# Transformer block with pooling mixer, neighbourhood attention and squared-ReLU MLP

A Trainium2 kernel in Tile, and a series of changes to it. Each change is traced through the code, then its result is given.

The kernel normalises 1024 tokens, transposes them on TensorE and splits every matmul operand into a high and a low part, so that `three` adds three products into one PSUM bank. Bias tables are built once in a `tb` pool and stored in the DRAM tiles `di` and `df`, from which `load_bias` reads them per head. The attention loop walks 64 tiles through `scores`, `softmax`, `turned`, `values` and `gathered` in a software pipeline, while `pump` advances a generator that projects later heads, pool groups and half of the output product on TensorE. Query, key and pool projection weights come in pairs from `load_w`, and `loaded()` hands them out in the order of `cols`. SBUF and PSUM tiles share slots by tag, and semaphores derived from each tile's access history order the engines and the DMAs.

## The reference

~~~python
import jax, jax.numpy as jnp
from jax import lax
import numpy as np
D_MODEL = 1024
BATCH = 1
SEQ = 1024
DEPTH = 1
MIX_WIDTH = D_MODEL
POOL_WIDTH = MIX_WIDTH // 2
POOL_WINDOWS = (2, 4, 8, 16)
N_POOL_GROUPS = len(POOL_WINDOWS)
POOL_GROUP = POOL_WIDTH // N_POOL_GROUPS
NA_WIDTH = MIX_WIDTH - POOL_WIDTH
NA_HEAD_DIM = 64
NA_HEADS = NA_WIDTH // NA_HEAD_DIM
GRID_W = 64
WIN_ROWS = 8
WIN_COLS = 16
COL_BLOCK = 16
COL_BAND = 2 * WIN_COLS
N_COL_BLOCKS = GRID_W // COL_BLOCK
D_FF = 4 * D_MODEL
IN_WIDTH = POOL_WIDTH + 3 * NA_WIDTH
EPS = 1e-6
kernel_name = "hybrid_pool_neighbourhood_attn_block"
def rmsnorm(x, g):
    x32 = x.astype(jnp.float32)
    y = x32 * lax.rsqrt(jnp.mean(jnp.square(x32), axis=-1, keepdims=True) + EPS)
    return y.astype(x.dtype) * g
def pool_mixer(u, w_pool, pool_scale):
    B, T, _ = u.shape
    u32 = u.astype(jnp.float32)
    cs = jnp.concatenate([jnp.zeros((B, 1, POOL_WIDTH), jnp.float32),
                          jnp.cumsum(u32, axis=1)], axis=1)
    t = jnp.arange(T)
    outs = []
    for gi, w in enumerate(POOL_WINDOWS):
        sl = slice(gi * POOL_GROUP, (gi + 1) * POOL_GROUP)
        lo = jnp.clip(t - w // 2, 0, T)
        hi = jnp.clip(t - w // 2 + w, 0, T)
        cs_g = cs[:, :, sl]
        win_sum = jnp.take(cs_g, hi, axis=1) - jnp.take(cs_g, lo, axis=1)
        mean = win_sum / (hi - lo).astype(jnp.float32)[None, :, None]
        outs.append(mean - u32[:, :, sl])
    pooled = jnp.stack(outs, axis=2).astype(u.dtype)
    mixed = jnp.einsum('btgc,gcd->btgd', pooled, w_pool)
    return mixed.reshape(B, T, POOL_WIDTH) * pool_scale
def neighbourhood_attention(q, k, v, rpb):
    B, T, H, dh = q.shape
    rows = T // GRID_W
    kr = min(WIN_ROWS, rows)
    scale = dh ** -0.5
    def to_grid(a):
        return a.reshape(B, rows, GRID_W, H, dh).transpose(0, 3, 1, 2, 4)
    q_g, k_g, v_g = to_grid(q), to_grid(k), to_grid(v)
    cols = np.arange(GRID_W)
    c0 = np.clip(cols - WIN_COLS // 2, 0, GRID_W - WIN_COLS)
    band_start = np.clip(np.arange(N_COL_BLOCKS) * COL_BLOCK - WIN_COLS // 2, 0, GRID_W - COL_BAND)
    key_cols = band_start[:, None] + np.arange(COL_BAND)
    q_cols = (np.arange(N_COL_BLOCKS) * COL_BLOCK)[:, None] + np.arange(COL_BLOCK)
    qc0 = c0[q_cols][:, :, None]
    kc = key_cols[:, None, :]
    col_ok = (kc >= qc0) & (kc < qc0 + WIN_COLS)
    dc_idx = np.clip(kc - q_cols[:, :, None] + WIN_COLS - 1, 0, 2 * WIN_COLS - 2)
    bias_c = rpb[:, :, dc_idx]
    col_ok_b = jnp.asarray(col_ok)[:, :, None, :]
    def row_block(r):
        r0 = jnp.clip(r - kr // 2, 0, rows - kr)
        k_rows = lax.dynamic_slice_in_dim(k_g, r0, kr, axis=2)
        v_rows = lax.dynamic_slice_in_dim(v_g, r0, kr, axis=2)
        k_band = jnp.take(k_rows, key_cols, axis=3)
        v_band = jnp.take(v_rows, key_cols, axis=3)
        q_row = lax.dynamic_index_in_dim(q_g, r, axis=2, keepdims=False)
        q_row = q_row.reshape(B, H, N_COL_BLOCKS, COL_BLOCK, dh)
        s = jnp.einsum('bhjqd,bhijkd->bhjqik', q_row, k_band).astype(jnp.float32) * scale
        dr_idx = r0 + jnp.arange(kr) - r + (WIN_ROWS - 1)
        bias = jnp.take(bias_c, dr_idx, axis=1).transpose(0, 2, 3, 1, 4)
        s = s + bias[None].astype(jnp.float32)
        s = jnp.where(col_ok_b, s, -jnp.inf)
        p = jax.nn.softmax(s.reshape(B, H, N_COL_BLOCKS, COL_BLOCK, kr * COL_BAND), axis=-1)
        p = p.reshape(B, H, N_COL_BLOCKS, COL_BLOCK, kr, COL_BAND).astype(v.dtype)
        o = jnp.einsum('bhjqik,bhijkd->bhjqd', p, v_band)
        return o.reshape(B, H, GRID_W, dh)
    out = lax.map(row_block, jnp.arange(rows))
    return out.transpose(1, 0, 3, 2, 4).reshape(B, T, H * dh)
def setup_inputs(seed: int = 0) -> dict:
    key = jax.random.key(seed)
    ks = jax.random.split(key, 12)
    f32 = jnp.float32
    x = jax.random.normal(ks[0], (BATCH, SEQ, D_MODEL), f32)
    norm_mix_g = 1.0 + 0.02 * jax.random.normal(ks[1], (DEPTH, D_MODEL), f32)
    w_in = jax.random.normal(ks[2], (DEPTH, D_MODEL, IN_WIDTH), f32) * D_MODEL ** -0.5
    w_pool = jax.random.normal(ks[3], (DEPTH, N_POOL_GROUPS, POOL_GROUP, POOL_GROUP), f32) * POOL_GROUP ** -0.5
    pool_scale = 1.0 + 0.1 * jax.random.normal(ks[4], (DEPTH, POOL_WIDTH), f32)
    rpb = 0.5 * jax.random.normal(ks[5], (DEPTH, NA_HEADS, 2 * WIN_ROWS - 1, 2 * WIN_COLS - 1), f32)
    w_out = jax.random.normal(ks[6], (DEPTH, MIX_WIDTH, D_MODEL), f32) * MIX_WIDTH ** -0.5
    norm_mlp_g = 1.0 + 0.02 * jax.random.normal(ks[7], (DEPTH, D_MODEL), f32)
    w_up = jax.random.normal(ks[8], (DEPTH, D_MODEL, D_FF), f32) * D_MODEL ** -0.5
    w_down = jax.random.normal(ks[9], (DEPTH, D_FF, D_MODEL), f32) * D_FF ** -0.5
    final_g = 1.0 + 0.02 * jax.random.normal(ks[10], (D_MODEL,), f32)
    return {"x": x, "norm_mix_g": norm_mix_g, "w_in": w_in, "w_pool": w_pool,
            "pool_scale": pool_scale, "rpb": rpb, "w_out": w_out,
            "norm_mlp_g": norm_mlp_g, "w_up": w_up, "w_down": w_down,
            "final_g": final_g}
def reference(x, norm_mix_g, w_in, w_pool, pool_scale, rpb, w_out,
              norm_mlp_g, w_up, w_down, final_g):
    B, T, _ = x.shape
    for l in range(DEPTH):
        h = rmsnorm(x, norm_mix_g[l])
        proj = h @ w_in[l]
        u = proj[..., :POOL_WIDTH]
        q, k, v = jnp.split(proj[..., POOL_WIDTH:], 3, axis=-1)
        q = q.reshape(B, T, NA_HEADS, NA_HEAD_DIM)
        k = k.reshape(B, T, NA_HEADS, NA_HEAD_DIM)
        v = v.reshape(B, T, NA_HEADS, NA_HEAD_DIM)
        a = pool_mixer(u, w_pool[l], pool_scale[l])
        b = neighbourhood_attention(q, k, v, rpb[l])
        x = x + jnp.concatenate([a, b], axis=-1) @ w_out[l]
        h = rmsnorm(x, norm_mlp_g[l])
        x = x + jnp.square(jax.nn.relu(h @ w_up[l])) @ w_down[l]
    return rmsnorm(x, final_g)
_drawn_inputs = setup_inputs
def setup_inputs(seed=0):
    import zlib
    import numpy as np
    out = dict(_drawn_inputs(seed))
    spreads = {}
    factors = {'norm_mix_g': 4.407, 'norm_mlp_g': 3.445, 'final_g': 2.916}
    for name, (base, spread) in spreads.items():
        noise = np.random.default_rng([zlib.crc32(name.encode()), seed]).standard_normal(out[name].shape)
        drawn = base * np.exp(spread * noise) if base else spread * noise
        out[name] = __import__('jax').numpy.asarray(drawn.astype(out[name].dtype))
    for name, factor in factors.items():
        out[name] = (out[name] * factor).astype(out[name].dtype)
    return out
~~~

## The kernel

This version passes the check below.

~~~python
from contextlib import ExitStack
import concourse.bass as bass
import concourse.tile as tile
from concourse import mybir
from concourse.masks import make_identity
from concourse._compat import with_exitstack
F32 = mybir.dt.float32
F32R = mybir.dt.float32r
AF = mybir.ActivationFunctionType
ALU = mybir.AluOpType
PSUM = bass.MemoryType.PSUM
DRAM = bass.MemoryType.DRAM
P = 128
T = 1024
D = 1024
DFF = 4096
NC8 = 8
HALF = 512
WINDOWS = (2, 4, 8, 16)
GW = 64
EPS = 1e-6
BIG = 1e30
BANDS = ((0, 24, 0), (8, 32, 1), (24, 32, 1), (40, 24, 2))
WIDTHS = (24, 32, 24)
WOFF = (0, 24, 56)
WSUM = 80
KR = 12
FBLK = 2
@with_exitstack
def block_kernel(ctx, tc, x, norm_mix_g, w_in, w_pool, pool_scale, rpb, w_out,
                 norm_mlp_g, w_up, w_down, final_g, out):
    nc = tc.nc
    x = x[0]
    w_in = w_in[0]
    w_pool = w_pool[0]
    rpb = rpb[0]
    w_out = w_out[0]
    w_up = w_up[0]
    w_down = w_down[0]
    out = out[0]
    const = ctx.enter_context(tc.tile_pool(name="const", bufs=1))
    dram = ctx.enter_context(tc.tile_pool(name="dram", bufs=1, space=DRAM))
    psum = ctx.enter_context(tc.tile_pool(name="psum", bufs=2, space=PSUM))
    small = ctx.enter_context(tc.tile_pool(name="small", bufs=4))
    k2 = ctx.enter_context(tc.tile_pool(name="k2", bufs=4))
    k4 = ctx.enter_context(tc.tile_pool(name="k4", bufs=16))
    k16 = ctx.enter_context(tc.tile_pool(name="k16", bufs=4))
    def bank(tag):
        return psum.tile([P, 512], F32, tag=tag, name=f"ps_{tag}")
    def t2(name, dt=F32):
        return k2.tile([P, 512], dt, tag="k2", name=name)
    def t4(name, dt=F32):
        return k4.tile([P, 1024], dt, tag="k4", name=name)
    def t4w(name):
        return k4.tile([P, 1040], F32, tag="k4", name=name)
    def t16(name):
        return k16.tile([P, 4096], F32R, tag="k16", name=name)
    def r32(ap):
        return ap.bitcast(F32)
    ident = const.tile([P, P], F32, name="ident")
    make_identity(nc, ident)
    mhalf = const.tile([P, 1], F32, name="mhalf")
    nc.gpsimd.memset(mhalf, -0.5)
    def split(hi, lo, src, lo_eng=None):
        nc.scalar.copy(out=hi, in_=src)
        (lo_eng or nc.vector).tensor_tensor(out=lo, in0=src, in1=r32(hi), op=ALU.subtract)
    def normed(src, g, hn):
        ssq = small.tile([P, 1], F32, tag="ssq", name="ssq")
        nc.scalar.activation(out=hn, in_=src, func=AF.Square, accum_out=ssq)
        ms = small.tile([P, 1], F32, tag="ms", name="ms")
        nc.vector.tensor_scalar(out=ms, in0=ssq, scalar1=1.0 / D, scalar2=EPS,
                                op0=ALU.mult, op1=ALU.add)
        rs = small.tile([P, 1], F32, tag="rs", name="rs")
        nc.gpsimd.tensor_tensor(out=rs, in0=ms, in1=mhalf, op=ALU.pow)
        nc.vector.scalar_tensor_tensor(out=hn, in0=src, scalar=rs, in1=g,
                                       op0=ALU.mult, op1=ALU.mult)
    def transposed(hn, hi, lo, t0, tags):
        for g in range(2):
            pt = bank(tags[g])
            for k in range(4):
                c = 4 * g + k
                nc.tensor.transpose(pt[:, k * P:(k + 1) * P], hn[:, c * P:(c + 1) * P], ident)
            split(hi[g][:, :, t0:t0 + P], lo[g][:, :, t0:t0 + P],
                  pt.rearrange("p (k t) -> p k t", k=4))
    def three(ps, wh, wl, ah, al, first, last):
        nc.tensor.matmul(ps, wh, ah, start=first, stop=False)
        yield
        nc.tensor.matmul(ps, wh, al, start=False, stop=False)
        yield
        nc.tensor.matmul(ps, wl, ah, start=False, stop=last)
        yield
    def run(steps):
        for _ in steps:
            pass
    def quads(ts):
        return [t.rearrange("p (c t) -> p c t", c=4) for t in ts]
    vd = dram.tile([T, HALF], F32, name="vd")
    ad = dram.tile([T, D], F32, name="ad")
    di = dram.tile([8, 5, 16, KR, WSUM], F32, name="di")
    df = dram.tile([8, 8, 16, 8, WSUM], F32, name="df")
    def load_w(col):
        raw = t4("wraw").rearrange("p (c n) -> p c n", c=NC8)
        nc.sync.dma_start(out=raw, in_=w_in[:, col:col + P].rearrange("(c p) n -> p c n", p=P))
        wh = t4("wh", F32R).rearrange("p (c n) -> p c n", c=NC8)
        wl = t4("wl", F32R).rearrange("p (c n) -> p c n", c=NC8)
        split(wh, wl, raw, lo_eng=nc.gpsimd)
        return wh, wl
    hh = quads([t16("hh0"), t16("hh1")])
    hl = quads([t16("hl0"), t16("hl1")])
    with ExitStack() as pv:
        vp = pv.enter_context(tc.tile_pool(name="vp", bufs=1))
        hp_ = pv.enter_context(tc.tile_pool(name="hn", bufs=2))
        wvh = vp.tile([P, NC8, HALF], F32R, name="wvh")
        wvl = vp.tile([P, NC8, HALF], F32R, name="wvl")
        gb = vp.tile([P, D], F32, name="gb")
        xts, raws = [], []
        def load_x(tt):
            xt = t4("xt")
            nc.sync.dma_start(out=xt, in_=x[tt * P:(tt + 1) * P, :])
            xts.append(xt)
        load_x(0)
        nc.sync.dma_start(out=gb, in_=norm_mix_g[0].partition_broadcast(P))
        for i in range(4):
            raw = t4("wvraw").rearrange("p (c n) -> p c n", c=2)
            nc.sync.dma_start(out=raw, in_=w_in[2 * i * P:2 * (i + 1) * P, 1536:2048]
                              .rearrange("(c p) n -> p c n", p=P))
            raws.append(raw)
            if i in (1, 3):
                load_x((i + 1) // 2)
        def norm_x(tt):
            hn = hp_.tile([P, D], F32, tag="hn", name="hn")
            normed(xts[tt], gb, hn)
            return hn
        def project_v(tt):
            tsl = slice(tt * P, (tt + 1) * P)
            ps = bank("pp")
            for c in range(NC8):
                g, k = divmod(c, 4)
                run(three(ps, hh[g][:, k, tsl], hl[g][:, k, tsl], wvh[:, c, :], wvl[:, c, :],
                          c == 0, c == NC8 - 1))
            vs = t2("vs")
            nc.scalar.copy(out=vs, in_=ps)
            nc.sync.dma_start(out=vd[tsl, :], in_=vs)
        transposed(norm_x(0), hh, hl, 0, ("S", "T"))
        for c in range(NC8):
            split(wvh[:, c, :], wvl[:, c, :], raws[c // 2][:, c % 2, :])
        hn = norm_x(1)
        for tt in range(NC8):
            if tt + 3 < NC8:
                load_x(tt + 3)
            if tt + 1 < NC8:
                transposed(hn, hh, hl, (tt + 1) * P, ("S", "T"))
            if tt + 2 < NC8:
                hn = norm_x(tt + 2)
            project_v(tt)
        order = ["q0", "q1", 3, 2, "q2", 1, 0, "q3"]
        cols = []
        for o in order:
            if isinstance(o, str):
                cols += [512 + int(o[1]) * P, 1024 + int(o[1]) * P]
            else:
                cols.append(o * P)
        weights = [load_w(cols.pop(0)) for _ in range(2)]
        def loaded():
            if cols:
                weights.append(load_w(cols.pop(0)))
            return weights.pop(0)
        with tc.tile_pool(name="tb", bufs=1) as tb:
            p0 = tb.tile([8, 15, 72], F32, name="p0")
            nc.gpsimd.memset(p0, 0.0)
            nc.sync.dma_start(out=p0[:, :, 32:63], in_=rpb)
            nc.vector.tensor_scalar(out=p0, in0=p0, scalar1=-1.0, scalar2=None, op0=ALU.mult)
            strip = tb.tile([P, 15, 32], F32, name="strip")
            for b in range(16):
                nc.sync.dma_start(out=strip[8 * b:8 * b + 8], in_=p0[:, :, 39 - b:71 - b])
            tf = tb.tile([P, 15, WSUM], F32, name="tf")
            for jt in range(3):
                w, o = WIDTHS[jt], WOFF[jt]
                so = 8 if jt == 0 else 0
                nc.vector.tensor_copy(out=tf[:, :, o:o + w], in_=strip[:, :, so:so + w])
                def keep(lo, hi, cm, cs, base):
                    nc.gpsimd.affine_select(
                        out=tf[:, :, o + lo:o + hi], in_=tf[:, :, o + lo:o + hi],
                        pattern=[[0, 15], [cs, hi - lo]], base=base + cs * lo,
                        channel_multiplier=cm, compare_op=ALU.is_ge, fill=BIG)
                if jt == 0:
                    keep(0, 24, -1, 8, 71)
                    keep(16, 24, 1, -8, 56)
                elif jt == 1:
                    keep(0, 32, -1, 8, 7)
                    keep(0, 32, 1, -8, 120)
                else:
                    keep(0, 8, -1, 8, 7)
                    keep(0, 24, 1, -8, 120)
            ti = tb.tile([P, 16, WSUM], F32, name="ti")
            nc.gpsimd.memset(ti, BIG)
            nc.vector.tensor_copy(out=ti[:, 4:12, :], in_=tf[:, 3:11, :])
            for s in range(4, 9):
                nc.sync.dma_start(out=di[:, s - 4].rearrange("h b r c -> b h (r c)"),
                                  in_=ti[:, 8 - s:8 - s + KR, :])
            for a in (0, 1, 2, 3, 5, 6, 7):
                nc.sync.dma_start(out=df[:, a].rearrange("h b r c -> b h (r c)"),
                                  in_=tf[:, 7 - a:15 - a, :])
    def project(w, pss, chunks=range(NC8), blocked=False):
        for th, ps in pss:
            sl = slice(th * HALF, (th + 1) * HALF)
            for c in chunks:
                g, k = divmod(c, 4)
                ah, al = hh[g][:, k, sl], hl[g][:, k, sl]
                if blocked:
                    ah = ah.rearrange("p (r j c) -> p j r c", r=8, j=4)
                    al = al.rearrange("p (r j c) -> p j r c", r=8, j=4)
                yield from three(ps, w[0][:, c, :], w[1][:, c, :], ah, al, c == 0, c == NC8 - 1)
    psc = const.tile([P, 4], F32, name="psc")
    with nc.allow_non_contiguous_dma(reason="512 scales"):
        nc.sync.dma_start(out=psc, in_=pool_scale.rearrange("o (g p) -> p (o g)", p=P))
    ef = const.tile([P, 4, 16], F32, name="ef")
    for g, w in enumerate(WINDOWS):
        for t in range(w // 2):
            nc.gpsimd.memset(ef[:, g, t:t + 1], w / (t + w // 2))
        for i in range(w // 2 - 1):
            nc.gpsimd.memset(ef[:, g, 8 + i:9 + i], w / (w - 1 - i))
    mixed = {}
    def pool_group(g, loaded):
        w = WINDOWS[g]
        wgt = loaded()
        u = t4w("u")
        nc.gpsimd.memset(u[:, 0:8], 0.0)
        nc.gpsimd.memset(u[:, 1032:1040], 0.0)
        for th in range(2):
            ps = bank("pp")
            yield from project(wgt, [(th, ps)])
            nc.scalar.copy(out=u[:, 8 + th * HALF:8 + (th + 1) * HALF], in_=ps)
        s = t4w("ps0")
        nc.vector.tensor_tensor(out=s[:, 1:1040], in0=u[:, 0:1039], in1=u[:, 1:1040], op=ALU.add)
        k, lo, hi = 1, 1, 1040
        while 2 * k < w:
            s2 = t4w("ps1")
            lo, hi = lo + k, hi - k
            nc.vector.tensor_tensor(out=s2[:, lo:hi], in0=s[:, lo - k:hi - k],
                                    in1=s[:, lo + k:hi + k], op=ALU.add)
            s, k = s2, 2 * k
        nl, nr = w // 2, w // 2 - 1
        nc.vector.tensor_tensor(out=s[:, 8:8 + nl], in0=s[:, 8:8 + nl],
                                in1=ef[:, g, 0:nl], op=ALU.mult)
        if nr:
            nc.vector.tensor_tensor(out=s[:, 1032 - nr:1032], in0=s[:, 1032 - nr:1032],
                                    in1=ef[:, g, 8:8 + nr], op=ALU.mult)
        wg = k2.tile([P, 512], F32, tag="k2", name="wr")[:, :P]
        nc.sync.dma_start(out=wg, in_=w_pool[g])
        wgs = k2.tile([P, 512], F32R, tag="k2", name="wgs")
        split(wgs[:, :P], wgs[:, P:2 * P], wg)
        def rest():
            nc.vector.scalar_tensor_tensor(out=u[:, 8:1032], in0=s[:, 8:1032], scalar=1.0 / w,
                                           in1=u[:, 8:1032], op0=ALU.mult, op1=ALU.subtract)
            plh = t4("plh", F32R)
            pll = t4("pll", F32R)
            split(plh, pll, u[:, 8:1032])
            return plh, pll
        def last(pl):
            mx = t4("mx")
            mixed[g] = mx
            for th in range(2):
                sl = slice(th * HALF, (th + 1) * HALF)
                ps = bank("pp")
                yield from three(ps, wgs[:, :P], wgs[:, P:2 * P], pl[0][:, sl], pl[1][:, sl], True, True)
                nc.scalar.activation(out=mx[:, sl], in_=ps, func=AF.Copy, scale=psc[:, g:g + 1])
        return rest, last
    with ExitStack() as pt_:
        bp = pt_.enter_context(tc.tile_pool(name="bp", bufs=1))
        qk = pt_.enter_context(tc.tile_pool(name="qk", bufs=10))
        sp = pt_.enter_context(tc.tile_pool(name="sp", bufs=4))
        bias = {}
        for e in range(2):
            for rb in range(2):
                bt = bp.tile([P, KR, WSUM], F32, name=f"bias{e}{rb}")
                nc.gpsimd.memset(bt, BIG)
                bias[e, rb] = bt
        def load_bias(h, e, rb):
            bt = bias[e, rb]
            if rb == 0:
                nc.sync.dma_start(out=bt[64:128], in_=di[h, 0:4].rearrange("s b r c -> (s b) r c"))
                nc.sync.dma_start(out=bt[0:64, 0:8, :], in_=df[h, 0:4].rearrange("s b r c -> (s b) r c"))
            else:
                nc.sync.dma_start(out=bt[0:80], in_=di[h].rearrange("s b r c -> (s b) r c"))
                nc.sync.dma_start(out=bt[80:128, 4:12, :], in_=df[h, 5:8].rearrange("s b r c -> (s b) r c"))
        def load_v(hp, j):
            c0, w, _ = BANDS[j]
            raw = t2("vraw").rearrange("p (c n) -> p c n", c=4)
            for c in range(4):
                src = bass.AP(vd.tensor, vd.offset + (c * 4 * GW + c0) * HALF + hp * P,
                              [[GW * HALF, 4], [HALF, w], [1, P]])
                nc.sync.dma_start(out=raw[:4 * w, c, :], in_=src)
            return raw
        def split_v(raw, j):
            w = BANDS[j][1]
            vhl = t4("vhl", F32R).rearrange("p (c s d) -> p c s d", c=4, s=4)
            split(vhl[:4 * w, :, 0:4:3, :], vhl[:4 * w, :, 1:3, :],
                  raw[:4 * w].rearrange("p c (e d) -> p c e d", e=2), lo_eng=nc.gpsimd)
            return vhl
        def tq(name):
            return qk.tile([P, T], F32R, tag="qk", name=name)
        def side(e):
            return slice(64 * e, 64 * e + 64), slice(64 - 64 * e, 128 - 64 * e)
        ready = {}
        def project_qk(hp, loaded, last_first=False):
            kl = tq("kl")
            q1 = [tq("q1") for _ in range(2)]
            k1 = [tq("k1") for _ in range(2)]
            ready[hp] = q1, k1, kl
            wgt = loaded()
            for th in range(2):
                ps = bank("pp")
                yield from project(wgt, [(th, ps)], blocked=True)
                for e in range(2):
                    me, ot = side(e)
                    psj = ps[me].rearrange("p (j n) -> p j n", j=4)
                    q5 = q1[e].rearrange("p (j b n) -> p j b n", j=4, b=2)
                    nc.scalar.mul(out=q5[me, :, th], in_=psj, mul=-0.125)
                    nc.vector.scalar_tensor_tensor(
                        out=q5[ot, :, th], in0=psj, scalar=-0.125,
                        in1=r32(q5[me, :, th]), op0=ALU.mult, op1=ALU.subtract)
            def evac(th, ps):
                sl = slice(th * HALF, (th + 1) * HALF)
                for e in range(2):
                    me, ot = side(e)
                    nc.scalar.copy(out=k1[e][me, sl], in_=ps[me])
                    nc.vector.tensor_tensor(out=kl[me, sl], in0=ps[me],
                                            in1=r32(k1[e][me, sl]), op=ALU.subtract)
                    nc.sync.dma_start(out=r32(k1[e][ot, sl]), in_=r32(k1[e][me, sl]))
            wgt = loaded()
            if last_first:
                pss = [(th, bank("pp")) for th in range(2)]
                yield from project(wgt, pss, range(4))
                yield from project(wgt, pss, range(4, NC8))
                for th, ps in pss:
                    evac(th, ps)
            else:
                for th in range(2):
                    ps = bank("pp")
                    yield from project(wgt, [(th, ps)])
                    evac(th, ps)
        tiles = [(hp, j, e, rb) for hp in range(4) for j in range(4) for e in range(2) for rb in range(2)]
        bs, vraw, vhls, state = [], {}, {}, {}
        def scores(i):
            hp, j, e, rb = tiles[i]
            q1, k1, kl = ready[hp]
            c0, w, jt = BANDS[j]
            n = KR * w
            me, _ = side(e)
            ks = (slice(4 * rb, 4 * rb + KR), slice(c0, c0 + w))
            qt = q1[e][:, (2 * j + rb) * P:(2 * j + rb + 1) * P]
            ps = bank("S")
            nc.tensor.matmul(ps[:, :n], qt, k1[e].rearrange("p (r c) -> p r c", c=GW)[:, ks[0], ks[1]],
                             start=True, stop=False)
            nc.tensor.matmul(ps[:, :n], qt[me], kl.rearrange("p (r c) -> p r c", c=GW)[me, ks[0], ks[1]],
                             start=False, stop=True)
            s = sp.tile([P, 384], F32, tag="s", name="s")
            mn = small.tile([P, 1], F32, tag="mn", name="mn")
            nc.vector.tensor_tensor_reduce(
                out=s[:, :n].rearrange("p (r c) -> p r c", c=w),
                in0=ps[:, :n].rearrange("p (r c) -> p r c", c=w),
                in1=bias[e, rb][:, :, WOFF[jt]:WOFF[jt] + w],
                scale=1.0, scalar=3e38, op0=ALU.add, op1=ALU.min, accum_out=mn)
            if j == 3 and hp < 3:
                load_bias(2 * hp + 2 + e, e, rb)
            return s, mn
        def softmax(i, s, mn):
            n = KR * BANDS[tiles[i][1]][1]
            sm = small.tile([P, 1], F32, tag="sm", name="sm")
            nc.scalar.activation(out=s[:, :n], in_=s[:, :n], func=AF.Exp,
                                 bias=mn, scale=-1.0, accum_out=sm)
            ri = small.tile([P, 1], F32, tag="ri", name="ri")
            nc.vector.reciprocal(out=ri, in_=sm)
            nc.gpsimd.tensor_scalar(out=s[:, :n], in0=s[:, :n], scalar1=ri,
                                    scalar2=1.0, op0=ALU.mult, op1=ALU.mult)
        def turned(i, s):
            w = BANDS[tiles[i][1]][1]
            pt = bank("T")
            for c in range(3):
                nc.tensor.transpose(pt[:4 * w, c * P:(c + 1) * P], s[:, c * 4 * w:(c + 1) * 4 * w], ident)
            pth = sp.tile([P, 3, 2, P], F32R, tag="pth", name="pth", bufs=2)
            split(pth[:4 * w, :, 0, :], pth[:4 * w, :, 1, :],
                  pt[:4 * w, :3 * P].rearrange("p (c q) -> p c q", c=3))
            return pth
        def values(i, pth):
            hp, j, e, rb = tiles[i]
            w = BANDS[j][1]
            if rb == 0:
                state["po"] = bank("O")
            po = state["po"]
            for c in range(3):
                nc.tensor.matmul(po[:, 256 * rb:256 * rb + 256],
                                 vhls[hp, j][:4 * w, c + rb, 2 * e:2 * e + 2, :],
                                 pth[:4 * w, c, :, :], start=(c == 0), stop=(c == 2))
            return po
        def gathered(i, po):
            hp, j, e, rb = tiles[i]
            if rb == 0:
                return
            me, ot = side(e)
            pov = po.rearrange("p (r l q) -> p r l q", r=2, l=2)
            o1 = sp.tile([P, 2, P], F32, tag="o1", name="o1", bufs=2)
            nc.scalar.copy(out=o1[me], in_=pov[ot, :, 0, :])
            nc.vector.tensor_tensor(out=o1[me], in0=pov[me, :, 0, :], in1=o1[me], op=ALU.add)
            bv = bs[hp].rearrange("p (r c) -> p r c", c=GW)[me, :, 16 * j:16 * j + 16]
            nc.vector.tensor_tensor(
                out=bv, in0=pov[me, :, 1, :].rearrange("p r (a b) -> p r a b", b=16),
                in1=o1[me].rearrange("p r (a b) -> p (r a) b", b=16), op=ALU.add)
        def wo_half(i):
            wh, wl = t16("woh"), t16("wol")
            for c in range(4):
                raw = t4("woraw")
                nc.sync.dma_start(out=raw, in_=w_out[i * HALF + c * P:i * HALF + (c + 1) * P, :])
                split(wh[:, c * D:(c + 1) * D], wl[:, c * D:(c + 1) * D], raw)
            return wh, wl
        def out_half(ms, wo, tt, nh, ps):
            tl = slice((tt % 4) * P, (tt % 4 + 1) * P)
            for c in range(4):
                sl = slice(c * D + nh * HALF, c * D + (nh + 1) * HALF)
                yield from three(ps, ms[c][:, 0, tl], ms[c][:, 1, tl], wo[0][:, sl], wo[1][:, sl],
                                 c == 0, c == 3)
        def m_split(src, th, pool, tag):
            m = pool.tile([P, 1024], F32R, tag=tag, name="msp").rearrange("p (l t) -> p l t", l=2)
            split(m[:, 0, :], m[:, 1, :], src[:, th * HALF:(th + 1) * HALF])
            return m
        wos = {}
        def out_pools():
            for th in range(2):
                ms = [m_split(mixed[g], th, *((k4, "k4"), (qk, "qk"))[th]) for g in range(4)]
                for tt in range(4 * th, 4 * th + 4):
                    xt = t4("xt")
                    nc.sync.dma_start(out=xt, in_=x[tt * P:(tt + 1) * P, :])
                    for nh in range(2):
                        nsl = slice(nh * HALF, (nh + 1) * HALF)
                        ps = bank("pp")
                        yield from out_half(ms, wos[0], tt, nh, ps)
                        nc.vector.tensor_tensor(out=xt[:, nsl], in0=ps, in1=xt[:, nsl], op=ALU.add)
                    nc.sync.dma_start(out=ad[tt * P:(tt + 1) * P, :], in_=xt)
        def filler():
            late = None
            for o in order[1:]:
                if isinstance(o, str):
                    last = o == "q3"
                    steps = project_qk(int(o[1]), loaded, last)
                    if last:
                        for _ in range(72):
                            next(steps)
                            yield
                        wos[0] = wo_half(0)
                    if late:
                        pl = late[0]()
                        for _ in range(12):
                            next(steps)
                            yield
                        yield from late[1](pl)
                        late = None
                    yield from steps
                else:
                    steps = pool_group(o, loaded)
                    if late:
                        pl = late[0]()
                        for _ in range(12):
                            next(steps)
                            yield
                        yield from late[1](pl)
                    late = yield from steps
            wos[1] = wo_half(1)
            yield from out_pools()
        for e in range(2):
            for rb in range(2):
                load_bias(e, e, rb)
        run(project_qk(0, loaded))
        vraw[0, 0] = load_v(0, 0)
        vhls[0, 0] = split_v(vraw[0, 0], 0)
        vraw[0, 1] = load_v(0, 1)
        fill = filler()
        def pump(n):
            for _ in range(n):
                next(fill, None)
        soft, turn = {}, {}
        for i in range(len(tiles) + 3):
            if i < len(tiles):
                hp, j, e, rb = tiles[i]
                if (j, e, rb) == (0, 0, 0):
                    bs.append(t4("bt"))
                soft[i], mn = scores(i)
            if i - 2 in soft:
                turn[i - 2] = turned(i - 2, soft.pop(i - 2))
            if i < len(tiles):
                softmax(i, soft[i], mn)
                if i % 4 == 1:
                    v = i // 4 + 1
                    if v < 16:
                        vhls[divmod(v, 4)] = split_v(vraw[divmod(v, 4)], v % 4)
                    if v + 1 < 16:
                        vraw[divmod(v + 1, 4)] = load_v(*divmod(v + 1, 4))
            pump(5)
            po = values(i - 3, turn.pop(i - 3)) if i - 3 in turn else None
            pump(6)
            if po is not None:
                gathered(i - 3, po)
        run(fill)
    def load_up(b):
        uw = t16("uw").rearrange("p (l c n) -> p l c n", l=2, c=NC8)
        for k in range(FBLK):
            raw = t4("uraw").rearrange("p (c n) -> p c n", c=NC8)
            col = (FBLK * b + k) * P
            nc.sync.dma_start(out=raw, in_=w_up[:, col:col + P].rearrange("(c p) n -> p c n", p=P))
            split(uw[:, 0, :, k * P:(k + 1) * P], uw[:, 1, :, k * P:(k + 1) * P], raw)
        return uw
    def load_down(b):
        dw = t16("dw").rearrange("p (l k n) -> p l k n", l=2, k=FBLK)
        for k in range(FBLK):
            raw = t4("draw")
            row = (FBLK * b + k) * P
            nc.sync.dma_start(out=raw, in_=w_down[row:row + P, :])
            split(dw[:, 0, k], dw[:, 1, k], raw, lo_eng=nc.gpsimd)
        return dw
    h2p = ctx.enter_context(tc.tile_pool(name="h2p", bufs=1))
    h2h = [h2p.tile([P, 4, T], F32R, name=f"h2h{g}") for g in range(2)]
    h2l = [h2p.tile([P, 4, T], F32R, name=f"h2l{g}") for g in range(2)]
    gb2 = t4("gb2")
    nc.sync.dma_start(out=gb2, in_=norm_mlp_g[0].partition_broadcast(P))
    acc = []
    hn = None
    ups, downs = {}, {}
    for th in range(2):
        ms = [m_split(b, th, k4, "k4") for b in bs]
        for tt in range(4 * th, 4 * th + 4):
            a = t4("acc")
            acc.append(a)
            nc.sync.dma_start(out=a, in_=ad[tt * P:(tt + 1) * P, :])
            for nh in range(2):
                nsl = slice(nh * HALF, (nh + 1) * HALF)
                ps = bank("pp")
                run(out_half(ms, wos[1], tt, nh, ps))
                nc.vector.tensor_tensor(out=a[:, nsl], in0=ps, in1=a[:, nsl], op=ALU.add)
            if hn is not None:
                transposed(hn, h2h, h2l, (tt - 1) * P, ("S", "T"))
            hn = t4("hn2")
            normed(a, gb2, hn)
            if tt == 5:
                ups[0] = load_up(0)
    def up_half(uw, k, th, m, tag):
        sl = slice(th * HALF, (th + 1) * HALF)
        ps = bank(tag)
        for c in range(NC8):
            g, i = divmod(c, 4)
            run(three(ps, uw[:, 0, c, k * P:(k + 1) * P], uw[:, 1, c, k * P:(k + 1) * P],
                      h2h[g][:, i, sl], h2l[g][:, i, sl], c == 0, c == NC8 - 1))
        r = t2("r")
        nc.scalar.activation(out=r, in_=ps, func=AF.Relu)
        nc.vector.tensor_tensor(out=r, in0=r, in1=r, op=ALU.mult)
        split(m[:, 0, :], m[:, 1, :], r)
    nb = DFF // P // FBLK
    for b in range(nb):
        uw = ups.pop(b)
        dw = load_down(b)
        ms = [[t4("u", F32R).rearrange("p (l t) -> p l t", l=2) for th in range(2)]
              for k in range(FBLK)]
        for th in range(2):
            for k in range(FBLK):
                up_half(uw, k, th, ms[k][th], ("S", "T")[k % 2])
            if b == 0 and th == 0:
                transposed(hn, h2h, h2l, 7 * P, ("O", "O"))
        if b + 1 < nb:
            ups[b + 1] = load_up(b + 1)
        else:
            gbf = t4("gbf")
            nc.sync.dma_start(out=gbf, in_=final_g.partition_broadcast(P))
        for tt in range(NC8):
            tl = slice((tt % 4) * P, (tt % 4 + 1) * P)
            for nh in range(2):
                nsl = slice(nh * HALF, (nh + 1) * HALF)
                ps = bank(("pp", "O")[nh])
                for k in range(FBLK):
                    m = ms[k][tt // 4]
                    run(three(ps, m[:, 0, tl], m[:, 1, tl], dw[:, 0, k, nsl], dw[:, 1, k, nsl],
                              k == 0, k == FBLK - 1))
                nc.vector.tensor_tensor(out=acc[tt][:, nsl], in0=ps, in1=acc[tt][:, nsl], op=ALU.add)
            if b == nb - 1:
                y = t4("y")
                normed(acc[tt], gbf, y)
                nc.sync.dma_start(out=out[tt * P:(tt + 1) * P, :], in_=y)
_INS = ['x', 'norm_mix_g', 'w_in', 'w_pool', 'pool_scale', 'rpb', 'w_out',
        'norm_mlp_g', 'w_up', 'w_down', 'final_g']
_OUTS = [((1, 1024, 1024), 'float32')]
def kernel(**inputs):
    import numpy as _np
    import concourse.bacc as _bacc
    import concourse.tile as _tile
    from concourse import mybir as _mybir
    from concourse.bass_utils import run_bass_kernel_spmd as _run
    nc = _bacc.Bacc("TRN2", target_bir_lowering=False, num_devices=1)
    arrays, args = {}, []
    for name in _INS:
        a = _np.ascontiguousarray(inputs[name])
        arrays[f"in_{name}_dram"] = a
        args.append(nc.dram_tensor(f"in_{name}_dram", a.shape, _mybir.dt.from_np(a.dtype), kind="ExternalInput").ap())
    for i, (shape, dtype) in enumerate(_OUTS):
        dt = _mybir.dt.from_np(_np.dtype(dtype))
        args.append(nc.dram_tensor(f"out_{i}_dram", shape, dt, kind="ExternalOutput").ap())
    with _tile.TileContext(nc) as tc:
        block_kernel(tc, *args)
    r = _run(nc, [arrays], core_ids=[0])
    return r.results[0]["out_0_dram"]
~~~

## The check

Each version is built for the chip and then run in the instruction-level simulator with its race detector on. The run must end, and the outputs must be finite and agree with the reference within bounds. A version can fail by a data race (a PSUM bank conflict among them), a semaphore race, a deadlock, NaN or inf, wrong values, a read of memory that it has not written, or a refusal by the build. The simulator fills memory that was never written with NaN and refuses most reads of bytes that still belong to an earlier tile. Tile gives a tile its slot at its first write; tiles of one tag take their slots in the order in which the code first writes them, while other ready work may be reordered; a deadlock over slots is found when the kernel is built.

## Change 1, to the kernel above

~~~diff
--- before.py
+++ after.py
@@ -153,18 +153,6 @@
             if tt + 2 < NC8:
                 hn = norm_x(tt + 2)
             project_v(tt)
-        order = ["q0", "q1", 3, 2, "q2", 1, 0, "q3"]
-        cols = []
-        for o in order:
-            if isinstance(o, str):
-                cols += [512 + int(o[1]) * P, 1024 + int(o[1]) * P]
-            else:
-                cols.append(o * P)
-        weights = [load_w(cols.pop(0)) for _ in range(2)]
-        def loaded():
-            if cols:
-                weights.append(load_w(cols.pop(0)))
-            return weights.pop(0)
         with tc.tile_pool(name="tb", bufs=1) as tb:
             p0 = tb.tile([8, 15, 72], F32, name="p0")
             nc.gpsimd.memset(p0, 0.0)
@@ -201,6 +189,13 @@
             for a in (0, 1, 2, 3, 5, 6, 7):
                 nc.sync.dma_start(out=df[:, a].rearrange("h b r c -> b h (r c)"),
                                   in_=tf[:, 7 - a:15 - a, :])
+    def load_w(col):
+        raw = t4("wraw").rearrange("p (c n) -> p c n", c=NC8)
+        nc.sync.dma_start(out=raw, in_=w_in[:, col:col + P].rearrange("(c p) n -> p c n", p=P))
+        wh = t4("wh", F32R).rearrange("p (c n) -> p c n", c=NC8)
+        wl = t4("wl", F32R).rearrange("p (c n) -> p c n", c=NC8)
+        split(wh, wl, raw, lo_eng=nc.gpsimd)
+        return wh, wl
     def project(w, pss, chunks=range(NC8), blocked=False):
         for th, ps in pss:
             sl = slice(th * HALF, (th + 1) * HALF)
@@ -437,6 +432,19 @@
                         yield from out_half(ms, wos[0], tt, nh, ps)
                         nc.vector.tensor_tensor(out=xt[:, nsl], in0=ps, in1=xt[:, nsl], op=ALU.add)
                     nc.sync.dma_start(out=ad[tt * P:(tt + 1) * P, :], in_=xt)
+        order = ["q0", "q1", 3, 2, "q2", 1, 0, "q3"]
+        cols = []
+        for o in order:
+            if isinstance(o, str):
+                cols += [512 + int(o[1]) * P, 1024 + int(o[1]) * P]
+            else:
+                cols.append(o * P)
+        weights = [load_w(cols[0])]
+        def loaded():
+            i = len(weights)
+            if i < len(cols):
+                weights.append(load_w(cols[i]))
+            return weights[i - 1]
         def filler():
             late = None
             for o in order[1:]:
@@ -478,28 +486,30 @@
         def pump(n):
             for _ in range(n):
                 next(fill, None)
-        soft, turn = {}, {}
-        for i in range(len(tiles) + 3):
+        soft = []
+        for i in range(len(tiles) + 2):
             if i < len(tiles):
                 hp, j, e, rb = tiles[i]
                 if (j, e, rb) == (0, 0, 0):
                     bs.append(t4("bt"))
-                soft[i], mn = scores(i)
-            if i - 2 in soft:
-                turn[i - 2] = turned(i - 2, soft.pop(i - 2))
+                s, mn = scores(i)
+                soft.append(s)
+            if i >= 2:
+                pth = turned(i - 2, soft[i - 2])
             if i < len(tiles):
-                softmax(i, soft[i], mn)
+                softmax(i, s, mn)
                 if i % 4 == 1:
                     v = i // 4 + 1
                     if v < 16:
                         vhls[divmod(v, 4)] = split_v(vraw[divmod(v, 4)], v % 4)
                     if v + 1 < 16:
                         vraw[divmod(v + 1, 4)] = load_v(*divmod(v + 1, 4))
+            pump(6)
+            if i >= 2:
+                po = values(i - 2, pth)
             pump(5)
-            po = values(i - 3, turn.pop(i - 3)) if i - 3 in turn else None
-            pump(6)
-            if po is not None:
-                gathered(i - 3, po)
+            if i >= 2:
+                gathered(i - 2, po)
         run(fill)
     def load_up(b):
         uw = t16("uw").rearrange("p (l c n) -> p l c n", l=2, c=NC8)
~~~

The weight schedule moves into the attention block with one load ahead instead of two, load_w is defined a second time, and values and gathered run two tiles behind scores instead of three. Two things are to be checked: whether values(i - 2, pth) always reads a pth and a vhls entry already written for that tile, and whether each loaded() call returns the pair for the cols entry its caller projects.

The loop makes 66 trips, so `i - 2` covers tiles 0 to 63. In each trip `turned(i - 2, soft[i - 2])` writes `pth` through `split`, and `values(i - 2, pth)` stands below it, so the dependency on that tile holds TensorE behind both writers. `vhls` for group 0 is made before the loop, and for group v in trip 4v − 3. `values` first needs group v in trip 4v + 2, five trips later. `gathered` receives the `po` returned in its own trip. Each trip still pumps 6 + 5 = 11 filler steps, so `ready` fills at the same rate.

`cols` has 12 entries. Four `project_qk` bodies call `loaded` twice and four `pool_group` bodies once, each body ending before the next entry of `order`. On call k, counted from 0, `i` is k + 1: entry k + 1 is appended while it exists, and `weights[i - 1]` is entry k. On call 11 `i` is 12, nothing is appended, and entry 11 is returned. The two `load_w` bodies are identical, so every caller projects its own columns.

Verdict: it passes the check.

Result: the version passed the check.

## Change 2, on top of change 1

~~~diff
--- before.py
+++ after.py
@@ -98,13 +98,6 @@
     ad = dram.tile([T, D], F32, name="ad")
     di = dram.tile([8, 5, 16, KR, WSUM], F32, name="di")
     df = dram.tile([8, 8, 16, 8, WSUM], F32, name="df")
-    def load_w(col):
-        raw = t4("wraw").rearrange("p (c n) -> p c n", c=NC8)
-        nc.sync.dma_start(out=raw, in_=w_in[:, col:col + P].rearrange("(c p) n -> p c n", p=P))
-        wh = t4("wh", F32R).rearrange("p (c n) -> p c n", c=NC8)
-        wl = t4("wl", F32R).rearrange("p (c n) -> p c n", c=NC8)
-        split(wh, wl, raw, lo_eng=nc.gpsimd)
-        return wh, wl
     hh = quads([t16("hh0"), t16("hh1")])
     hl = quads([t16("hl0"), t16("hl1")])
     with ExitStack() as pv:
@@ -206,6 +199,55 @@
                     ah = ah.rearrange("p (r j c) -> p j r c", r=8, j=4)
                     al = al.rearrange("p (r j c) -> p j r c", r=8, j=4)
                 yield from three(ps, w[0][:, c, :], w[1][:, c, :], ah, al, c == 0, c == NC8 - 1)
+    order = ["q0", "q1", 3, 2, "q2", 1, 0, "q3"]
+    cols = []
+    for o in order:
+        if isinstance(o, str):
+            cols += [512 + int(o[1]) * P, 1024 + int(o[1]) * P]
+        else:
+            cols.append(o * P)
+    weights = [load_w(cols[0]), load_w(cols[1])]
+    def loaded():
+        i = len(weights)
+        if i < len(cols):
+            weights.append(load_w(cols[i]))
+        return weights[i - 2]
+    with tc.tile_pool(name="tb", bufs=1) as tb:
+        p0 = tb.tile([8, 15, 72], F32, name="p0")
+        nc.gpsimd.memset(p0, 0.0)
+        nc.sync.dma_start(out=p0[:, :, 32:63], in_=rpb)
+        nc.vector.tensor_scalar(out=p0, in0=p0, scalar1=-1.0, scalar2=None, op0=ALU.mult)
+        strip = tb.tile([P, 15, 32], F32, name="strip")
+        for b in range(16):
+            nc.sync.dma_start(out=strip[8 * b:8 * b + 8], in_=p0[:, :, 39 - b:71 - b])
+        tf = tb.tile([P, 15, WSUM], F32, name="tf")
+        for jt in range(3):
+            w, o = WIDTHS[jt], WOFF[jt]
+            so = 8 if jt == 0 else 0
+            nc.vector.tensor_copy(out=tf[:, :, o:o + w], in_=strip[:, :, so:so + w])
+            def keep(lo, hi, cm, cs, base):
+                nc.gpsimd.affine_select(
+                    out=tf[:, :, o + lo:o + hi], in_=tf[:, :, o + lo:o + hi],
+                    pattern=[[0, 15], [cs, hi - lo]], base=base + cs * lo,
+                    channel_multiplier=cm, compare_op=ALU.is_ge, fill=BIG)
+            if jt == 0:
+                keep(0, 24, -1, 8, 71)
+                keep(16, 24, 1, -8, 56)
+            elif jt == 1:
+                keep(0, 32, -1, 8, 7)
+                keep(0, 32, 1, -8, 120)
+            else:
+                keep(0, 8, -1, 8, 7)
+                keep(0, 24, 1, -8, 120)
+        ti = tb.tile([P, 16, WSUM], F32, name="ti")
+        nc.gpsimd.memset(ti, BIG)
+        nc.vector.tensor_copy(out=ti[:, 4:12, :], in_=tf[:, 3:11, :])
+        for s in range(4, 9):
+            nc.sync.dma_start(out=di[:, s - 4].rearrange("h b r c -> b h (r c)"),
+                              in_=ti[:, 8 - s:8 - s + KR, :])
+        for a in (0, 1, 2, 3, 5, 6, 7):
+            nc.sync.dma_start(out=df[:, a].rearrange("h b r c -> b h (r c)"),
+                              in_=tf[:, 7 - a:15 - a, :])
     psc = const.tile([P, 4], F32, name="psc")
     with nc.allow_non_contiguous_dma(reason="512 scales"):
         nc.sync.dma_start(out=psc, in_=pool_scale.rearrange("o (g p) -> p (o g)", p=P))
~~~

The early load_w is dropped, and a two-ahead weight schedule and a second copy of the tb table block are added after project, ahead of the schedule and after the table block already present. Two things are to be checked: whether di and df hold the right tables, with both sets of writes ordered before load_bias reads them, and whether project_qk and pool_group receive the right pair from the loaded in force when they run.

Both `tb` blocks run the same statements on `rpb`, so they store the same bytes in `di` slabs 0 to 4 and `df` slabs 0 to 3 and 5 to 7. `load_bias` reads exactly those slabs. All these transfers are issued from `nc.sync`; the Trainium skill, under "DMA: Bandwidth & Descriptors", states that a shared queue does not order dependent DMAs and that the completion semaphore does. `di` and `df` are tracked tiles, so overlapping writes, and the later reads, wait for earlier completions.

The `loaded` with `weights[i - 2]` is rebound, together with `weights`, inside the attention block. No call lies between the two bindings: `project_qk(0, loaded)` and `filler` both follow the second. There the list restarts with one pair, call k finds `i` = k + 1 and returns entry k, and call 11 returns entry 11. The two loads made earlier occupy six of 16 `k4` slots and have no reader beyond their own `split`, so they are released. `load_w` is bound before its first call.

Verdict: it passes the check.

Result: the version passed the check.

## Change 3, to the kernel above

~~~diff
--- before.py
+++ after.py
@@ -437,6 +437,19 @@
                         yield from out_half(ms, wos[0], tt, nh, ps)
                         nc.vector.tensor_tensor(out=xt[:, nsl], in0=ps, in1=xt[:, nsl], op=ALU.add)
                     nc.sync.dma_start(out=ad[tt * P:(tt + 1) * P, :], in_=xt)
+        order = ["q0", "q1", 3, 2, "q2", 1, 0, "q3"]
+        cols = []
+        for o in order:
+            if isinstance(o, str):
+                cols += [512 + int(o[1]) * P, 1024 + int(o[1]) * P]
+            else:
+                cols.append(o * P)
+        weights = [load_w(cols[0])]
+        def loaded():
+            i = len(weights)
+            if i < len(cols):
+                weights.append(load_w(cols[i]))
+            return weights[i - 1]
         def filler():
             late = None
             for o in order[1:]:
~~~

A second order, cols, weights and loaded are added before filler, loading one entry ahead, while the earlier ones with their two loads stay. Two things are to be checked: whether the wh and wl tiles of the first two loads give their k4 slots back, and whether every loaded() call, from project_qk(0, loaded) through filler, returns the pair for the cols entry its caller needs.

The two early `load_w` calls inside `pv` write six tiles of tag `k4`: two `wraw`, two `wh` and two `wl`, out of 16 slots. Their accessors are the load, the ScalarE copy and the GpSimd subtraction in `split`. The second `weights = [load_w(cols[0])]` rebinds the name, so no matmul ever reads them. A slot returns when the recorded accessors of its tile have finished, whatever Python list held it. None of these accessors waits for a later tile, so all six slots come back.

The first `loaded` is never called, because `project_qk(0, loaded)` and `filler` come after the second `def loaded()`. The new `cols` is complete with 12 entries and is indexed without being popped. On call k `i` is k + 1, entry k + 1 is appended if it exists, and entry k is returned. Calls 0 and 1 give 512 and 1024 to head pair 0, calls 4 and 5 give 384 and 256 to groups 3 and 2, and calls 10 and 11 give 896 and 1408 to head pair 3. Each caller gets its own columns.

Verdict: it passes the check.

Result: the version passed the check.

## Change 4, on top of change 2

~~~diff
--- before.py
+++ after.py
@@ -146,42 +146,6 @@
             if tt + 2 < NC8:
                 hn = norm_x(tt + 2)
             project_v(tt)
-        with tc.tile_pool(name="tb", bufs=1) as tb:
-            p0 = tb.tile([8, 15, 72], F32, name="p0")
-            nc.gpsimd.memset(p0, 0.0)
-            nc.sync.dma_start(out=p0[:, :, 32:63], in_=rpb)
-            nc.vector.tensor_scalar(out=p0, in0=p0, scalar1=-1.0, scalar2=None, op0=ALU.mult)
-            strip = tb.tile([P, 15, 32], F32, name="strip")
-            for b in range(16):
-                nc.sync.dma_start(out=strip[8 * b:8 * b + 8], in_=p0[:, :, 39 - b:71 - b])
-            tf = tb.tile([P, 15, WSUM], F32, name="tf")
-            for jt in range(3):
-                w, o = WIDTHS[jt], WOFF[jt]
-                so = 8 if jt == 0 else 0
-                nc.vector.tensor_copy(out=tf[:, :, o:o + w], in_=strip[:, :, so:so + w])
-                def keep(lo, hi, cm, cs, base):
-                    nc.gpsimd.affine_select(
-                        out=tf[:, :, o + lo:o + hi], in_=tf[:, :, o + lo:o + hi],
-                        pattern=[[0, 15], [cs, hi - lo]], base=base + cs * lo,
-                        channel_multiplier=cm, compare_op=ALU.is_ge, fill=BIG)
-                if jt == 0:
-                    keep(0, 24, -1, 8, 71)
-                    keep(16, 24, 1, -8, 56)
-                elif jt == 1:
-                    keep(0, 32, -1, 8, 7)
-                    keep(0, 32, 1, -8, 120)
-                else:
-                    keep(0, 8, -1, 8, 7)
-                    keep(0, 24, 1, -8, 120)
-            ti = tb.tile([P, 16, WSUM], F32, name="ti")
-            nc.gpsimd.memset(ti, BIG)
-            nc.vector.tensor_copy(out=ti[:, 4:12, :], in_=tf[:, 3:11, :])
-            for s in range(4, 9):
-                nc.sync.dma_start(out=di[:, s - 4].rearrange("h b r c -> b h (r c)"),
-                                  in_=ti[:, 8 - s:8 - s + KR, :])
-            for a in (0, 1, 2, 3, 5, 6, 7):
-                nc.sync.dma_start(out=df[:, a].rearrange("h b r c -> b h (r c)"),
-                                  in_=tf[:, 7 - a:15 - a, :])
     def load_w(col):
         raw = t4("wraw").rearrange("p (c n) -> p c n", c=NC8)
         nc.sync.dma_start(out=raw, in_=w_in[:, col:col + P].rearrange("(c p) n -> p c n", p=P))
@@ -474,19 +438,6 @@
                         yield from out_half(ms, wos[0], tt, nh, ps)
                         nc.vector.tensor_tensor(out=xt[:, nsl], in0=ps, in1=xt[:, nsl], op=ALU.add)
                     nc.sync.dma_start(out=ad[tt * P:(tt + 1) * P, :], in_=xt)
-        order = ["q0", "q1", 3, 2, "q2", 1, 0, "q3"]
-        cols = []
-        for o in order:
-            if isinstance(o, str):
-                cols += [512 + int(o[1]) * P, 1024 + int(o[1]) * P]
-            else:
-                cols.append(o * P)
-        weights = [load_w(cols[0])]
-        def loaded():
-            i = len(weights)
-            if i < len(cols):
-                weights.append(load_w(cols[i]))
-            return weights[i - 1]
         def filler():
             late = None
             for o in order[1:]:
@@ -528,30 +479,28 @@
         def pump(n):
             for _ in range(n):
                 next(fill, None)
-        soft = []
-        for i in range(len(tiles) + 2):
+        soft, turn = {}, {}
+        for i in range(len(tiles) + 3):
             if i < len(tiles):
                 hp, j, e, rb = tiles[i]
                 if (j, e, rb) == (0, 0, 0):
                     bs.append(t4("bt"))
-                s, mn = scores(i)
-                soft.append(s)
-            if i >= 2:
-                pth = turned(i - 2, soft[i - 2])
+                soft[i], mn = scores(i)
+            if i - 2 in soft:
+                turn[i - 2] = turned(i - 2, soft.pop(i - 2))
             if i < len(tiles):
-                softmax(i, s, mn)
+                softmax(i, soft[i], mn)
                 if i % 4 == 1:
                     v = i // 4 + 1
                     if v < 16:
                         vhls[divmod(v, 4)] = split_v(vraw[divmod(v, 4)], v % 4)
                     if v + 1 < 16:
                         vraw[divmod(v + 1, 4)] = load_v(*divmod(v + 1, 4))
+            pump(5)
+            po = values(i - 3, turn.pop(i - 3)) if i - 3 in turn else None
             pump(6)
-            if i >= 2:
-                po = values(i - 2, pth)
-            pump(5)
-            if i >= 2:
-                gathered(i - 2, po)
+            if po is not None:
+                gathered(i - 3, po)
         run(fill)
     def load_up(b):
         uw = t16("uw").rearrange("p (l c n) -> p l c n", l=2, c=NC8)
~~~

The tb block inside pv and the one-ahead weight schedule are removed, leaving the later tb block and the two-ahead schedule, and values and gathered return to three tiles behind scores. Two things are to be checked: whether the remaining tb block fills di and df before load_bias reads them, and whether return weights[i - 2] gives each loaded() call the pair for the cols entry its caller projects.

The remaining `tb` block writes `di` slabs 0 to 4 and `df` slabs 0 to 3 and 5 to 7, which are all that `load_bias` reads. It stands before the attention block, and the dependencies on the two DRAM tiles make the reads wait for the writes. The tables hold.

`weights` starts with two pairs, and `cols` has 12 entries for 12 calls. On call k, counted from 0, `i` is k + 2 while there is something to append, so calls 0 to 9 return entries 0 to 9. Call 9 appends entry 11, and the list stays at 12. Call 10 finds `i` = 12 and returns `weights[10]`, columns 896 to 1023, the queries of head pair 3. Call 11 finds `i` = 12 again and returns `weights[10]` once more.

That last call is the second `wgt = loaded()` of `project_qk(3, ...)`, which needs entry 11, columns from 1408. So `k1` and `kl` hold query projections, tiles 48 to 63 score queries against queries, and `bs[3]` carries finite but wrong values for heads 6 and 7 into every output row through `out_half`.

Verdict: it gives wrong values.

Result: the version gave wrong values.

~~~text
output 0 (1, 1024, 1024): relative error 5.717e-01 (under 2e-2 is asked for); farthest at (0, 628, 322): -2.79593563079834 for 5.830639362335205
~~~
